# Two-layer transformer trunk: gated FFNs, two attention mixers, gated embeddings

A Trainium2 kernel in Tile, and a series of changes to it. Each change is traced through the code, then its result is given.

The kernel keeps 256 tokens of width 1024 in two resident buffers `h[0]` and `h[1]` of 128 rows each, and runs two layers of FFN, attention mixer, FFN and gated embedding over them. Every weight matrix is loaded by `nc.sync` into a `raw` buffer and split into a rounded high part and a remainder, and TensorE adds the three products of `PASSES` into PSUM banks. `Act.fin` transposes and splits `h[t]` for the next projection, and `inv_rms` forms the inverse root mean square from ScalarE squares and a short chain of [128, 1] steps. `boundary` scales a block's result by that value and adds it to `h[t]`. Buffers rotate through pools with fixed slot counts, and the order between engines comes from the tracked reads and writes of each buffer.

## The inputs

The reference program's inputs, by name, type and shape:

~~~text
x: float32 [1, 256, 1024]
p: float32 [2, 1, 256, 256]
norm_g: float32 [2, 8, 1024]
ffn_wi: float32 [2, 2, 1024, 5632]
ffn_wo: float32 [2, 2, 2816, 1024]
ple_proj: float32 [2, 256, 1024]
ple_gate: float32 [2, 1024, 1024]
a_wqkv: float32 [1, 1024, 4608]
a_wo: float32 [1, 512, 1024]
b_wqkv: float32 [1, 1024, 1536]
b_wo: float32 [1, 1024, 1024]
b_sink: float32 [1, 16]
c_wqkv: float32 [0, 1024, 3072]
c_wo: float32 [0, 1024, 1024]
c_rpb: float32 [0, 16, 15, 31]
~~~

## The kernel

This version passes the check below.

~~~python
from contextlib import ExitStack
import concourse.bass as bass
import concourse.tile as tile
from concourse import mybir
from concourse.masks import make_identity
from concourse._compat import with_exitstack
F32 = mybir.dt.float32
F32R = mybir.dt.float32r
I32 = mybir.dt.int32
AF = mybir.ActivationFunctionType
ALU = mybir.AluOpType
P = 128
D = 1024
KT = D // P
DFF = 2816
NJ = DFF // 256
DH = 64
EPS = 1e-6
PASSES = ((0, 0), (0, 1), (1, 0))
@with_exitstack
def trunk_kernel(ctx, tc, x, p, norm_g, ffn_wi, ffn_wo, ple_proj, ple_gate, a_wqkv, a_wo,
                 b_wqkv, b_wo, b_sink, rope, mask_a, mask_b, out):
    nc = tc.nc
    pool = lambda name, bufs, **kw: ctx.enter_context(tc.tile_pool(name=name, bufs=bufs, **kw))
    const = pool("const", 1)
    stat = pool("stat", 8)
    raws = pool("raws", 4)
    wts = pool("wts", 9)
    hgs = pool("hgs", 1)
    m4 = pool("m4", 11)
    w2 = pool("w2", 12)
    ps_y = pool("ps_y", 4, space=bass.MemoryType.PSUM)
    ps_a = pool("ps_a", 2, space=bass.MemoryType.PSUM)
    ps_t = pool("ps_t", 2, space=bass.MemoryType.PSUM)
    ident = const.tile([P, P], F32, name="ident")
    make_identity(nc, ident)
    h = [const.tile([P, D], F32, name=f"h{t}") for t in range(2)]
    def small():
        return stat.tile([P, 1], F32, name="small", tag="small", bufs=40)
    def w2_tile(shape, dt=F32):
        return w2.tile(shape, dt, name="w2t", tag="w2t")
    def m4_tile(shape, dt=F32):
        return m4.tile(shape, dt, name="m4t", tag="m4t")
    def bank(which, shape=(P, 512)):
        pl = {"y": ps_y, "a": ps_a, "t": ps_t}[which]
        return pl.tile(list(shape), F32, name=f"ps{which}", tag=f"ps{which}")
    def split(dst_hi, dst_lo, src):
        nc.scalar.copy(dst_hi, src)
        nc.vector.tensor_tensor(dst_lo, src, dst_hi.bitcast(F32), ALU.subtract)
    def weight(loads, later=False):
        raw = raws.tile([P, 1024], F32, name="raw", tag="raw")
        w = wts.tile([P, 2, 1024], F32R, name="w", tag="w")
        for dst, src in loads:
            nc.sync.dma_start(dst(raw), src)
        def halves():
            for i in range(0, 1024, 512):
                split(w[:, 0, i:i + 512], w[:, 1, i:i + 512], raw[:, i:i + 512])
            return w
        if later:
            return halves
        split(w[:, 0, :], w[:, 1, :], raw)
        return w
    def weight_kt2(src, c, cols, later=False):
        n = len(cols)
        wd = 512 // n
        v = src[c * 256:(c + 1) * 256, :].rearrange("(kt p) f -> p kt f", p=P)
        return weight([
            (lambda r, i=i: r.rearrange("p (kt f) -> p kt f", kt=2)[:, :, i * wd:(i + 1) * wd],
             v[:, :, c0:c0 + wd]) for i, c0 in enumerate(cols)], later)
    def weight_rows(src, k):
        return weight([(lambda r: r, src[k * P:(k + 1) * P, :])])
    def inv_rms(parts, factor):
        k = 256.0 / (3.0 * factor)
        accs = []
        for a in parts:
            junk = w2_tile([P, 512])
            s = small()
            nc.scalar.activation(junk, a, AF.Square, scale=k / 32.0, accum_out=s)
            accs.append(s)
        v, z0, t0, z1, t1, q, r = [small() for _ in range(7)]
        stt = nc.vector.scalar_tensor_tensor
        nc.vector.tensor_scalar(v, accs[0], accs[1], EPS * k * k, ALU.add, ALU.add)
        nc.vector.tensor_scalar(z0.bitcast(I32), v.bitcast(I32), -0.5, 1597463007.0 - 2.0 ** 31, ALU.mult, ALU.add)
        stt(t0, z0, z0, v, ALU.mult, ALU.mult)
        stt(z1, t0, -3.0, z0, ALU.add, ALU.mult)
        stt(t1, z1, z1, v, ALU.mult, ALU.mult)
        stt(q, t1, -40.0 / 3.0, t1, ALU.add, ALU.mult)
        stt(r, q, 80.0, z1, ALU.add, ALU.mult)
        return r
    def load_g(row):
        gb = const.tile([P, D], F32, name="gb", tag="gb", bufs=2)
        nc.sync.dma_start(gb, norm_g[row // 8, row % 8:row % 8 + 1, :].partition_broadcast(P))
        return gb
    class Act:
        def __init__(self, t, row):
            self.t, self.row, self.T = t, row, None
        def fin(self):
            if self.T is not None:
                return
            t = self.t
            self.T = hgs.tile([P, 2, D], F32R, name=f"hgT{t}", tag=f"hgT{t}")
            for q in range(2):
                pt = bank("t")
                for k in range(4):
                    kk = 4 * q + k
                    nc.tensor.transpose(pt[:, k * P:(k + 1) * P], h[t][:, kk * P:(kk + 1) * P], ident)
                hg = w2_tile([P, 4, P])
                nc.vector.tensor_tensor(hg, pt.rearrange("p (k q) -> p k q", k=4),
                                        gcol[:, 4 * q:4 * q + 4, self.row].unsqueeze(2).broadcast_to([P, 4, P]), ALU.mult)
                qs = slice(q * 512, (q + 1) * 512)
                split(self.T[:, 0, qs], self.T[:, 1, qs], hg.rearrange("p k q -> p (k q)"))
            self.rstd = inv_rms([h[t][:, 0:512], h[t][:, 512:1024]], 1.0)
    def boundary(t, y, gb, factor, row):
        yg = []
        for i in range(2):
            g = w2_tile([P, 512])
            nc.vector.tensor_tensor(g, y[i], gb[:, i * 512:(i + 1) * 512], ALU.mult)
            yg.append(g)
        r = inv_rms(y, factor)
        for i in range(2):
            s = slice(i * 512, (i + 1) * 512)
            nc.vector.scalar_tensor_tensor(h[t][:, s], yg[i], r, h[t][:, s], ALU.mult, ALU.add)
        if row is not None:
            return Act(t, row)
    def lhs(a, hl, k):
        return a.T[:, hl, k * P:(k + 1) * P]
    def nothing():
        pass
    def proj(ps, a, ws, mid=nothing, part=range(4)):
        a.fin()
        for c in part:
            for k in range(2):
                for n, (xh, wh) in enumerate(PASSES):
                    nc.tensor.matmul(ps, lhs(a, xh, 2 * c + k), ws[c][:, wh, k * 512:(k + 1) * 512],
                                     start=(c == 0 and k == 0 and n == 0), stop=(c == 3 and k == 1 and n == 2))
            if c == 1:
                mid()
    def rowprods(y, lhsf, ws, first=True, last=True, tail=2, after=None):
        n = len(ws)
        tail = min(tail, n) if last else 0
        def one(k, half):
            for i, (xh, wh) in enumerate(PASSES):
                nc.tensor.matmul(y[half], lhsf(k, xh), ws[k][:, wh, half * 512:(half + 1) * 512],
                                 start=(first and k == 0 and i == 0), stop=(last and k == n - 1 and i == 2))
        for k in range(n - tail):
            for half in range(2):
                one(k, half)
            if after:
                after(k)
        for half in range(2):
            for k in range(n - tail, n):
                one(k, half)
    def ffn(acts, wi, wo, gb, row, nxt, first=None):
        w1, w2s, sus, uT, y, fps = {}, {}, {}, {}, {}, {}
        if first:
            w1[0] = first
        def f1(t, j, mid=nothing, part=range(4)):
            if j not in w1:
                w1[j] = [weight_kt2(wi, c, (j * 256, DFF + j * 256)) for c in range(4)]
            if 0 in part:
                fps[t] = bank("a")
            ps = fps[t]
            proj(ps, acts[t], w1[j], mid, part)
            if 3 not in part:
                return
            su = w2_tile([P, 2, 256])
            nc.scalar.activation(su[:, 0, :], ps[:, 0:256], AF.Silu, scale=acts[t].rstd)
            nc.vector.scalar_tensor_tensor(su[:, 1, :], ps[:, 256:512], acts[t].rstd, su[:, 0, :],
                                           ALU.mult, ALU.mult)
            sus[t, j] = su
        def tr(t, j):
            su = sus.pop((t, j))
            pt = bank("t")
            for f in range(2):
                nc.tensor.transpose(pt[:, f * P:(f + 1) * P], su[:, 1, f * P:(f + 1) * P], ident)
            u = w2_tile([P, 2, 256], F32R)
            split(u[:, 0, :], u[:, 1, :], pt[:, 0:256])
            uT[t, j] = u
        def f2(t, j):
            if j not in w2s:
                w2s[j] = [weight_rows(wo, 2 * j + f) for f in range(2)]
            if j == 0:
                y[t] = [bank("y") for _ in range(2)]
            u = uT.pop((t, j))
            rowprods(y[t], lambda f, hl: u[:, hl, f * P:(f + 1) * P], w2s[j], j == 0, j == NJ - 1)
        f1(0, 0)
        f1(0, 1, acts[1].fin)
        tr(0, 0)
        f1(1, 0)
        tr(0, 1)
        f2(0, 0)
        f1(1, 1)
        tr(1, 0)
        f2(1, 0)
        for j in range(2, NJ - 1):
            f1(0, j)
            tr(1, j - 1)
            f1(1, j)
            tr(0, j)
            f2(0, j - 1)
            f2(1, j - 1)
        j = NJ - 1
        f1(0, j)
        tr(1, j - 1)
        f2(0, j - 1)
        tr(0, j)
        f1(1, j, part=(0, 1))
        f2(0, j)
        a0 = boundary(0, y[0], gb, 0.5, row)
        f1(1, j, part=(2, 3))
        f2(1, j - 1)
        nxt()
        tr(1, j)
        a0.fin()
        f2(1, j)
        a1 = boundary(1, y[1], gb, 0.5, row)
        return [a0, a1]
    rp = const.tile([P, 2, 32], F32, name="rp")
    def rope_(q, t, nh):
        v = q.rearrange("p (h d) -> p h d", d=DH)
        rt = w2_tile([P, 2, 8, 16])
        cc = rp[:, t, 0:16].unsqueeze(1).broadcast_to([P, nh, 16])
        sn = rp[:, t, 16:24].unsqueeze(1).broadcast_to([P, nh, 8])
        sp = rp[:, t, 24:32].unsqueeze(1).broadcast_to([P, nh, 8])
        a, b = rt[:, 0, 0:nh, :], rt[:, 1, 0:nh, :]
        nc.vector.tensor_tensor(b[:, :, 0:8], v[:, :, 8:16], sn, ALU.mult)
        nc.vector.tensor_tensor(b[:, :, 8:16], v[:, :, 0:8], sp, ALU.mult)
        nc.vector.tensor_tensor(a, v[:, :, 0:16], cc, ALU.mult)
        nc.vector.tensor_tensor(v[:, :, 0:16], a, b, ALU.add)
    def neg_scaled(a):
        r = small()
        nc.vector.tensor_scalar(r, a.rstd, -0.125, None, ALU.mult)
        return r
    def heads_T(src, dst, t, n):
        pt = bank("t")
        for i in range(n):
            nc.tensor.transpose(pt[:, i * P:(i + 1) * P], src[:, i * P:(i + 1) * P], ident)
        nc.scalar.copy(dst, pt[:, 0:n * P].rearrange("p (n q) -> p n q", n=n))
    def pv_out(o_ps, oT, slot):
        split(oT[:, 0, slot, :], oT[:, 1, slot, :], o_ps[:, 0:P])
    def transpose_p(sm_of, kts):
        pt = bank("t")
        for i, a in enumerate(kts):
            nc.tensor.transpose(pt[:, i * P:(i + 1) * P], sm_of(a), ident)
        pT = w2_tile([P, 4, P])
        nc.scalar.copy(pT, pt.rearrange("p (n q) -> p n q", n=4))
        return pT
    def out_proj(t, oTs, ws, y):
        rowprods(y, lambda k, hl: oTs[k // 4][:, hl, k % 4, :], ws)
    def mixer_a(acts, gb, row):
        msk = const.tile([P, 2, 512], F32, name="msk", tag="msk")
        nc.sync.dma_start(msk, mask_a.rearrange("(t p) k -> p t k", p=P))
        ns = {}
        def nscale(t):
            if t not in ns:
                ns[t] = neg_scaled(acts[t])
            return ns[t]
        V = {}
        qT, kT = {}, {}
        pend = []
        def flush():
            while pend:
                pend.pop()()
        def block(kind, g):
            ws = [weight_kt2(a_wqkv[0], c, ((kind * 3 + g) * 512,)) for c in range(4)]
            if kind == 2:
                dst = V[g] = m4_tile([P, 2, 512])
            else:
                dst = (qT, kT)[kind][g] = m4_tile([P, 4, 256])
            def one(t, mid=flush):
                ps = bank("a")
                proj(ps, acts[t], ws, mid)
                if kind == 2:
                    nc.scalar.activation(dst[:, t, :], ps, AF.Copy, scale=acts[t].rstd)
                    return
                q = w2_tile([P, 512])
                nc.scalar.activation(q, ps, AF.Copy, scale=nscale(t) if kind == 0 else acts[t].rstd)
                rope_(q, t, 8)
                pend.append(lambda: heads_T(q, dst[:, :, t * P:(t + 1) * P], t, 4))
            return one
        def scores(t, hd):
            rows = slice(64 * (hd % 2), 64 * (hd % 2) + 64)
            pr = hd // 2
            s = bank("y")
            qs = slice(t * P, (t + 1) * P)
            for g, (c0, ks) in enumerate(((0, slice(0, 256)), (256, qs), (384, qs))):
                n = ks.stop - ks.start
                nc.tensor.matmul(s[:, c0:c0 + n], qT[g][rows, pr, qs], kT[g][rows, pr, ks], start=True, stop=True)
            sm = w2_tile([P, 512])
            mn, den, rd = small(), small(), small()
            nc.vector.tensor_tensor_reduce(sm, s, msk[:, t, :], 1.0, 3e38, ALU.add, ALU.min, accum_out=mn)
            nc.scalar.activation(sm, sm, AF.Exp, scale=-1.0, bias=mn, accum_out=den)
            nc.vector.reciprocal(rd, den)
            nc.vector.tensor_scalar(sm, sm, rd, None, ALU.mult)
            return sm
        oT, o_ps = {}, {}
        pTs = {}
        def trans(t, hd):
            sm = sms.pop((t, hd))
            pTs[t, hd] = transpose_p(lambda i: sm[:, i * P:(i + 1) * P], range(4))
        def values(t, hd):
            pT = pTs.pop((t, hd))
            if hd % 2 == 0:
                o_ps[t] = bank("a")
            rows = slice(64 * (hd % 2), 64 * (hd % 2) + 64)
            for i, (g, kt) in enumerate(((0, 0), (0, 1), (1, t), (2, t))):
                nc.tensor.matmul(o_ps[t][rows, 0:P], V[g][:, kt, hd * DH:(hd + 1) * DH], pT[:, i, :],
                                 start=(i == 0), stop=(i == 3))
            if hd == 0:
                oT[t] = m4_tile([P, 2, 4, P], F32R)
            if hd % 2 == 1:
                pv_out(o_ps[t], oT[t], hd // 2)
        b0 = block(2, 0)
        b0(0)
        b1 = block(2, 1)
        b1(0, acts[1].fin)
        b0(1)
        b1(1)
        for g in range(3):
            for kind in range(2):
                b = block(kind, g)
                b(0)
                b(1)
        b = block(2, 2)
        b(0)
        sms = {}
        units = [(t, hd) for t in range(2) for hd in range(8)]
        def score(n):
            if n < len(units):
                sms[units[n]] = scores(*units[n])
        b(1, lambda: [score(n) for n in range(2)])
        return attend(units, score, trans, values, 2,
                      [lambda k=k: weight_rows(a_wo[0], k) for k in range(4)],
                      lambda t: [oT[t]], gb, row)
    def attend(units, score, trans, values, done, wload, oTs, gb, row):
        ahead = 4
        for n in range(done, ahead):
            score(n)
        trans(*units[0])
        res, ws = [], []
        def finish(t):
            if not ws:
                ws.extend(f() for f in wload)
            y = [bank("y") for _ in range(2)]
            out_proj(t, oTs(t), ws, y)
            res.append(boundary(t, y, gb, 1.0, row))
        for n, u in enumerate(units):
            score(n + ahead)
            if n + 1 < len(units):
                trans(*units[n + 1])
            values(*u)
            if n == 8:
                finish(0)
        res[0].fin()
        finish(1)
        return res
    def mixer_b(acts, gb, row):
        msk = const.tile([P, 2, 512], F32, name="msk", tag="msk")
        nc.sync.dma_start(msk[:, :, 0:256], mask_b.rearrange("(t p) k -> p t k", p=P))
        nsk = const.tile([P, 16], F32, name="nsk")
        nc.sync.dma_start(nsk, b_sink[0:1, :].partition_broadcast(P))
        nc.vector.tensor_scalar(nsk, nsk, -1.0, None, ALU.mult)
        ns = {}
        def nscale(t):
            if t not in ns:
                ns[t] = neg_scaled(acts[t])
            return ns[t]
        V = m4_tile([P, 2, 256])
        kT = m4_tile([P, 2, 256])
        qT = [m4_tile([P, 4, 256]) for _ in range(2)]
        pend = []
        def flush():
            while pend:
                pend.pop()()
        def kv_block():
            ws = [weight_kt2(b_wqkv[0], c, (1024,)) for c in range(4)]
            def one(t, mid=flush):
                ps = bank("a")
                proj(ps, acts[t], ws, mid)
                k = w2_tile([P, 512])
                nc.scalar.activation(k[:, 0:256], ps[:, 0:256], AF.Copy, scale=acts[t].rstd)
                nc.scalar.activation(V[:, t, :], ps[:, 256:512], AF.Copy, scale=acts[t].rstd)
                rope_(k[:, 0:256], t, 4)
                pend.append(lambda: heads_T(k, kT[:, :, t * P:(t + 1) * P], t, 2))
            return one
        def q_block(a):
            ws = [weight_kt2(b_wqkv[0], c, (a * 512,)) for c in range(4)]
            def one(t, mid=flush):
                ps = bank("a")
                proj(ps, acts[t], ws, mid)
                q = w2_tile([P, 512])
                nc.scalar.activation(q.rearrange("p (i u d) -> p u i d", u=2, d=DH),
                                     ps.rearrange("p (u i d) -> p u i d", u=2, d=DH),
                                     AF.Copy, scale=nscale(t))
                rope_(q, t, 8)
                pend.append(lambda: heads_T(q, qT[a][:, :, t * P:(t + 1) * P], t, 4))
            return one
        def scores(t, un):
            a, ih, u = un // 4, un // 2 % 2, un % 2
            s = bank("y")
            sm = w2_tile([P, 2, 257])
            mn = stat.tile([P, 2], F32, name="pair", tag="pair", bufs=12)
            den = stat.tile([P, 2], F32, name="pair", tag="pair", bufs=12)
            rd = stat.tile([P, 2], F32, name="pair", tag="pair", bufs=12)
            rows = slice(64 * u, 64 * u + 64)
            hd0 = 8 * a + 4 * u + 2 * ih
            for i in range(2):
                nc.tensor.matmul(s[:, i * 256:(i + 1) * 256], qT[a][rows, 2 * ih + i, t * P:(t + 1) * P],
                                 kT[rows, a, :], start=True, stop=True)
            nc.vector.tensor_copy(sm[:, :, 256], nsk[:, hd0:hd0 + 2])
            for i in range(2):
                nc.vector.tensor_tensor_reduce(sm[:, i, 0:256], s[:, i * 256:(i + 1) * 256], msk[:, t, 0:256], 1.0,
                                               nsk[:, hd0 + i:hd0 + i + 1], ALU.add, ALU.min,
                                               accum_out=mn[:, i:i + 1])
                nc.scalar.activation(sm[:, i, :], sm[:, i, :], AF.Exp, scale=-1.0, bias=mn[:, i:i + 1],
                                     accum_out=den[:, i:i + 1])
            nc.vector.reciprocal(rd, den)
            for i in range(2):
                nc.vector.tensor_scalar(sm[:, i, 0:256], sm[:, i, 0:256], rd[:, i:i + 1], None, ALU.mult)
            return sm
        oT, o_ps = {}, {}
        pTs = {}
        def trans(t, un):
            sm = sms.pop((t, un))
            pTs[t, un] = transpose_p(lambda n: sm[:, n // 2, (n % 2) * P:(n % 2 + 1) * P], range(4))
        def values(t, un):
            a, ih, u = un // 4, un // 2 % 2, un % 2
            pT = pTs.pop((t, un))
            if u == 0:
                o_ps[t] = bank("a")
            kv = 2 * a + u
            for i in range(2):
                for kt in range(2):
                    nc.tensor.matmul(o_ps[t][64 * u:64 * u + 64, i * P:(i + 1) * P], V[:, kt, kv * DH:(kv + 1) * DH],
                                     pT[:, 2 * i + kt, :], start=(kt == 0), stop=(kt == 1))
            if un % 4 == 0:
                oT[t, a] = m4_tile([P, 2, 4, P], F32R)
            if u == 1:
                o = oT[t, a]
                split(o[:, 0, 2 * ih:2 * ih + 2, :].rearrange("p n q -> p (n q)"),
                      o[:, 1, 2 * ih:2 * ih + 2, :].rearrange("p n q -> p (n q)"), o_ps[t][:, 0:256])
        def wo_pair(k):
            a, i = divmod(k, 4)
            r0 = (8 * a + i) * DH
            return weight([(lambda r, u=u: r[64 * u:64 * u + 64, :], b_wo[0, r0 + 256 * u:r0 + 256 * u + 64, :])
                           for u in range(2)])
        b0 = kv_block()
        b0(0)
        b1 = q_block(0)
        b1(0, acts[1].fin)
        b0(1)
        b1(1)
        b = q_block(1)
        b(0)
        units = [(t, un) for t in range(2) for un in range(8)]
        sms = {}
        def score(n):
            if n < len(units):
                sms[units[n]] = scores(*units[n])
        b(1, lambda: [score(n) for n in range(2)])
        flush()
        return attend(units, score, trans, values, 2, [lambda k=k: wo_pair(k) for k in range(8)],
                      lambda t: [oT[t, 0], oT[t, 1]], gb, row)
    def emb_load(layer):
        pin = w2_tile([P, 2, 256])
        load_tokens([pin[:, t, :] for t in range(2)], p[layer, 0])
        def prep():
            pt = bank("t")
            for k in range(2):
                for t in range(2):
                    c0 = k * 256 + t * P
                    nc.tensor.transpose(pt[:, c0:c0 + P], pin[:, t, k * P:(k + 1) * P], ident)
            pT = m4_tile([P, 2, 512], F32R)
            split(pT[:, 0, :], pT[:, 1, :], pt)
            return pT
        return prep
    def emb(layer, pT):
        ws = [weight_rows(ple_proj[layer], k) for k in range(2)]
        e = []
        for t in range(2):
            ps = [bank("a") for _ in range(2)]
            rowprods(ps, lambda k, hl: pT[:, hl, k * 256 + t * P:k * 256 + (t + 1) * P], ws)
            et = m4_tile([P, D])
            for i in range(2):
                nc.scalar.activation(et[:, i * 512:(i + 1) * 512], ps[i], AF.Copy, scale=0.5)
            e.append(et)
        return e
    def ple(acts, e, layer, gb, row):
        ws, res = [], []
        for t in range(2):
            acts[t].fin()
            if not ws:
                ws = [weight_rows(ple_gate[layer], k) for k in range(8)]
            z = [bank("y") for _ in range(2)]
            if t == 0:
                rowprods(z, lambda k, hl: lhs(acts[0], hl, k), ws,
                         after=lambda k: acts[1].fin() if k == 5 else None)
            else:
                rowprods(z, lambda k, hl: lhs(acts[1], hl, k), ws, tail=2 if row is not None else 8,
                         after=lambda k: res[0].fin() if k == 5 and row is not None else None)
            r = small()
            nc.vector.tensor_scalar(r, acts[t].rstd, 0.5, None, ALU.mult)
            vs = []
            for i in range(2):
                s = slice(i * 512, (i + 1) * 512)
                th = w2_tile([P, 512])
                nc.scalar.activation(th, z[i], AF.Tanh, scale=r)
                nc.vector.scalar_tensor_tensor(e[t][:, s], th, 1.0, e[t][:, s], ALU.add, ALU.mult)
                vs.append(e[t][:, s])
            res.append(boundary(t, vs, gb, 1.0, row))
            if row is None:
                store_tokens(t)
        return res
    def load_tokens(dsts, src):
        v = src.rearrange("(m r) d -> r m d", r=4)
        for t in range(2):
            for s in range(2):
                nc.sync.dma_start(dsts[t][64 * s:64 * s + 64, :], v[2 * t + s])
    def store_tokens(t):
        v = out[0].rearrange("(m r) d -> r m d", r=4)
        for s in range(2):
            nc.sync.dma_start(v[2 * t + s], h[t][64 * s:64 * s + 64, :])
    v = x[0].rearrange("(m r) d -> r m d", r=4)
    for r in range(2):
        nc.sync.dma_start(h[0][64 * r:64 * r + 64, :], v[r])
    gall = m4_tile([16, D])
    nc.sync.dma_start(gall, norm_g.rearrange("l n d -> (l n) d"))
    first = [weight_kt2(ffn_wi[0, 0], c, (0, DFF), later=True) for c in range(4)]
    for r in range(2):
        nc.sync.dma_start(h[1][64 * r:64 * r + 64, :], v[2 + r])
    gcol = const.tile([P, KT, 16], F32, name="gcol")
    pt = bank("t")
    for k in range(KT):
        nc.tensor.transpose(pt[:, 16 * k:16 * k + 16], gall[:, k * P:(k + 1) * P], ident[0:16, 0:16])
    nc.vector.tensor_copy(gcol.rearrange("p k n -> p (k n)"), pt[:, 0:16 * KT])
    acts = [Act(t, 0) for t in range(2)]
    acts[0].fin()
    first = [f() for f in first]
    load_tokens([rp[:, t, :] for t in range(2)], rope)
    for layer in range(2):
        b = 8 * layer
        acts = ffn(acts, ffn_wi[layer, 0], ffn_wo[layer, 0], load_g(b + 1), b + 2, nothing, None if layer else first)
        acts = (mixer_a if layer == 0 else mixer_b)(acts, load_g(b + 3), b + 4)
        box = []
        prep = emb_load(layer)
        acts = ffn(acts, ffn_wi[layer, 1], ffn_wo[layer, 1], load_g(b + 5), b + 6,
                   lambda: box.append(emb(layer, prep())))
        acts = ple(acts, box[0], layer, load_g(b + 7), b + 8 if layer == 0 else None)
_INS = ['x', 'p', 'norm_g', 'ffn_wi', 'ffn_wo', 'ple_proj', 'ple_gate', 'a_wqkv', 'a_wo', 'b_wqkv', 'b_wo', 'b_sink']
_OUT = (1, 256, 1024)
def _tables():
    import numpy as np
    n = 256
    pos = np.arange(n, dtype=np.float32)
    inv = np.float32(500000.0) ** (-np.arange(0, 16, 2, dtype=np.float32) / np.float32(16))
    ang = pos[:, None] * inv[None, :].astype(np.float32)
    c, s = np.cos(ang).astype(np.float32), np.sin(ang).astype(np.float32)
    rope = np.concatenate([c, c, -s, s], axis=1)
    order = np.concatenate([np.arange(r, n, 4) for r in range(4)])
    rel = order[None, :] - order[:, None]
    big = np.float32(1e30)
    zero = np.float32(0.0)
    own = np.stack([np.arange(128) + 128 * (i // 128) for i in range(n)])
    orel = np.take_along_axis(rel, own, axis=1)
    ma = np.concatenate([
        np.where(np.abs(rel) <= 64, zero, big),
        np.where((orel % 4 == 0) & (np.abs(orel) <= 256), zero, big),
        np.where((orel % 16 == 0) & (np.abs(orel) <= 1024), zero, big)], axis=1).astype(np.float32)
    mb = np.where(np.abs(rel) <= 128, zero, big).astype(np.float32)
    return {"rope": rope, "mask_a": ma, "mask_b": mb}
def kernel(**inputs):
    import numpy as _np
    import concourse.bacc as _bacc
    import concourse.tile as _tile
    from concourse.bass_utils import run_bass_kernel_spmd as _run
    nc = _bacc.Bacc("TRN2", target_bir_lowering=False, num_devices=1)
    arrays, args = {}, []
    for name, a in [(n, inputs[n]) for n in _INS] + list(_tables().items()):
        a = _np.ascontiguousarray(a)
        arrays[f"in_{name}_dram"] = a
        args.append(nc.dram_tensor(f"in_{name}_dram", a.shape, mybir.dt.from_np(a.dtype), kind="ExternalInput").ap())
    args.append(nc.dram_tensor("out_dram", _OUT, F32, kind="ExternalOutput").ap())
    with _tile.TileContext(nc) as tc:
        trunk_kernel(tc, *args)
    r = _run(nc, [arrays], core_ids=[0])
    return r.results[0]["out_dram"]
~~~

## The check

Each version is built for the chip and then run in the instruction-level simulator with its race detector on. The run must end, and the outputs must be finite and agree with the reference within bounds. A version can fail by a data race (a PSUM bank conflict among them), a semaphore race, a deadlock, NaN or inf, wrong values, a read of memory that it has not written, or a refusal by the build. The simulator fills memory that was never written with NaN and refuses most reads of bytes that still belong to an earlier tile. Tile gives a tile its slot at its first write; tiles of one tag take their slots in the order in which the code first writes them, while other ready work may be reordered; a deadlock over slots is found when the kernel is built.

## Change 1, to the kernel above

~~~diff
--- before.py
+++ after.py
@@ -478,11 +478,15 @@
         ws = [weight_rows(ple_proj[layer], k) for k in range(2)]
         e = []
         for t in range(2):
-            ps = [bank("a") for _ in range(2)]
-            rowprods(ps, lambda k, hl: pT[:, hl, k * 256 + t * P:k * 256 + (t + 1) * P], ws)
             et = m4_tile([P, D])
             for i in range(2):
-                nc.scalar.activation(et[:, i * 512:(i + 1) * 512], ps[i], AF.Copy, scale=0.5)
+                ps = bank("a")
+                for k in range(2):
+                    for n, (xh, wh) in enumerate(PASSES):
+                        nc.tensor.matmul(ps, pT[:, xh, k * 256 + t * P:k * 256 + (t + 1) * P],
+                                         ws[k][:, wh, i * 512:(i + 1) * 512],
+                                         start=(k == 0 and n == 0), stop=(k == 1 and n == 2))
+                nc.scalar.activation(et[:, i * 512:(i + 1) * 512], ps, AF.Copy, scale=0.5)
             e.append(et)
         return e
     def ple(acts, e, layer, gb, row):
@@ -518,13 +522,16 @@
                 nc.sync.dma_start(dsts[t][64 * s:64 * s + 64, :], v[2 * t + s])
     def store_tokens(t):
         v = out[0].rearrange("(m r) d -> r m d", r=4)
-        for s in range(2):
-            nc.sync.dma_start(v[2 * t + s], h[t][64 * s:64 * s + 64, :])
+        for i in range(2):
+            for s in range(2):
+                c = slice(i * 512, (i + 1) * 512)
+                nc.sync.dma_start(v[2 * t + s][:, c], h[t][64 * s:64 * s + 64, c])
     v = x[0].rearrange("(m r) d -> r m d", r=4)
-    for r in range(2):
-        nc.sync.dma_start(h[0][64 * r:64 * r + 64, :], v[r])
     gall = m4_tile([16, D])
     nc.sync.dma_start(gall, norm_g.rearrange("l n d -> (l n) d"))
+    for i in range(2):
+        for r in range(2):
+            nc.sync.dma_start(h[0][64 * r:64 * r + 64, i * 512:(i + 1) * 512], v[r][:, i * 512:(i + 1) * 512])
     first = [weight_kt2(ffn_wi[0, 0], c, (0, DFF), later=True) for c in range(4)]
     for r in range(2):
         nc.sync.dma_start(h[1][64 * r:64 * r + 64, :], v[2 + r])
~~~

This change makes `emb` fill and drain one `bank("a")` per column half, and splits the stores in `store_tokens` and the load of `h[0]`, now after `gall`, into column halves. Two things are to be checked: whether each `ps` in `emb` accumulates all six products between its `start` and `stop` before it is read, and whether the split transfers cover every element of `h[0]` and `out` in the right order.

Each `ps` is a [128, 512] fp32 bank, 2 KiB per partition. For one `t` and `i`, `k` takes two values and `PASSES` three, so six matmuls write it; `start` is true only at `k == 0 and n == 0`, `stop` only at `k == 1 and n == 2`. The PSUM page of the Trainium skill has a group's first matmul reset the bank's written bits and the others add. The activation into half `i` of `et` is issued after the sixth and reads what all six write, so it waits for them. `ps_a` has two slots; a third bank waits only for the first bank's activation, which stands earlier. The place holds.

The load makes four transfers of 64 by 512, which fill 128 by 1024 of `h[0]` before the transposes in `fin` read it. The stores make eight, 262,144 elements, all of `out`. Rows `64 * s:64 * s + 64` of `h[t]` go to `v[2 * t + s]`, the stride-4 rows they were loaded from. `store_tokens(t)` follows `boundary`, and each store half reads one of its two 512-column writes. Both places hold.

Verdict: it passes the check.

Result: the version passed the check.

## Change 2, to the kernel above

~~~diff
--- before.py
+++ after.py
@@ -78,14 +78,14 @@
             nc.scalar.activation(junk, a, AF.Square, scale=k / 32.0, accum_out=s)
             accs.append(s)
         v, z0, t0, z1, t1, q, r = [small() for _ in range(7)]
-        stt = nc.vector.scalar_tensor_tensor
-        nc.vector.tensor_scalar(v, accs[0], accs[1], EPS * k * k, ALU.add, ALU.add)
-        nc.vector.tensor_scalar(z0.bitcast(I32), v.bitcast(I32), -0.5, 1597463007.0 - 2.0 ** 31, ALU.mult, ALU.add)
-        stt(t0, z0, z0, v, ALU.mult, ALU.mult)
-        stt(z1, t0, -3.0, z0, ALU.add, ALU.mult)
-        stt(t1, z1, z1, v, ALU.mult, ALU.mult)
-        stt(q, t1, -40.0 / 3.0, t1, ALU.add, ALU.mult)
-        stt(r, q, 80.0, z1, ALU.add, ALU.mult)
+        ts = nc.gpsimd.tensor_scalar
+        ts(v, accs[0], accs[1], EPS * k * k, ALU.add, ALU.add)
+        ts(z0.bitcast(I32), v.bitcast(I32), -0.5, 1597463007.0 - 2.0 ** 31, ALU.mult, ALU.add)
+        ts(t0, z0, z0, v, ALU.mult, ALU.mult)
+        ts(z1, t0, -3.0, z0, ALU.add, ALU.mult)
+        ts(t1, z1, z1, v, ALU.mult, ALU.mult)
+        ts(q, t1, -40.0 / 3.0, t1, ALU.add, ALU.mult)
+        ts(r, q, 80.0, z1, ALU.add, ALU.mult)
         return r
     def load_g(row):
         gb = const.tile([P, D], F32, name="gb", tag="gb", bufs=2)
@@ -93,7 +93,7 @@
         return gb
     class Act:
         def __init__(self, t, row):
-            self.t, self.row, self.T = t, row, None
+            self.t, self.row, self.T, self._rstd = t, row, None, None
         def fin(self):
             if self.T is not None:
                 return
~~~

This change issues the seven small steps of `inv_rms` after the squares as `nc.gpsimd.tensor_scalar`, and adds an unused field `_rstd` to `Act`. Two things are to be checked: whether `tensor_scalar` with `[P, 1]` operands such as `z0` and `v` computes what `scalar_tensor_tensor` computed, and whether the `I32` step that forms `z0` from the bits of `v` gives a valid starting value on GpSimd.

`tensor_scalar` computes (input op0 first scalar) op1 second scalar, and a [P, 1] scalar gives one value per partition. Every tile here comes from `small()` and is one column wide, so a per-partition scalar and an elementwise operand are the same value. `ts(t0, z0, z0, v, ALU.mult, ALU.mult)` gives z0*z0*v, `ts(z1, t0, -3.0, z0, ALU.add, ALU.mult)` gives (t0 - 3)*z0, and the `t1`, `q` and `r` lines follow the same form. The operands lie in SBUF; `Square` on ScalarE still does the PSUM reads, which GpSimd could not do. The first place holds.

The `I32` step multiplies the bits of `v` by -0.5 and adds -550020641. The GPSIMD page of the Trainium skill states that its ordinary elementwise path computes in fp32, which is VectorE's arithmetic too. The bits of a positive finite `v` lie below 2139095040, so the result stays between -1.62e9 and -5.5e8, inside int32, and the rounding shifts it by less than 2**8, a small part of a 2**23 mantissa. `z0` is a valid negative estimate of 1/sqrt(v), and the two refinement steps follow it. Both places hold.

Verdict: it passes the check.

Result: the version passed the check.

## Change 3, on top of change 1

~~~diff
--- before.py
+++ after.py
@@ -16,6 +16,8 @@
 NJ = DFF // 256
 DH = 64
 EPS = 1e-6
+LO = 512
+WARM = 9
 PASSES = ((0, 0), (0, 1), (1, 0))
 @with_exitstack
 def trunk_kernel(ctx, tc, x, p, norm_g, ffn_wi, ffn_wo, ple_proj, ple_gate, a_wqkv, a_wo,
@@ -58,7 +60,9 @@
             return w
         if later:
             return halves
-        split(w[:, 0, :], w[:, 1, :], raw)
+        nc.scalar.copy(w[:, 0, :], raw)
+        for i in range(0, 1024, LO):
+            nc.vector.tensor_tensor(w[:, 1, i:i + LO], raw[:, i:i + LO], w[:, 0, i:i + LO].bitcast(F32), ALU.subtract)
         return w
     def weight_kt2(src, c, cols, later=False):
         n = len(cols)
@@ -78,9 +82,9 @@
             nc.scalar.activation(junk, a, AF.Square, scale=k / 32.0, accum_out=s)
             accs.append(s)
         v, z0, t0, z1, t1, q, r = [small() for _ in range(7)]
-        stt = nc.vector.scalar_tensor_tensor
-        nc.vector.tensor_scalar(v, accs[0], accs[1], EPS * k * k, ALU.add, ALU.add)
-        nc.vector.tensor_scalar(z0.bitcast(I32), v.bitcast(I32), -0.5, 1597463007.0 - 2.0 ** 31, ALU.mult, ALU.add)
+        stt = nc.gpsimd.scalar_tensor_tensor
+        nc.gpsimd.tensor_scalar(v, accs[0], accs[1], EPS * k * k, ALU.add, ALU.add)
+        nc.gpsimd.tensor_scalar(z0.bitcast(I32), v.bitcast(I32), -0.5, 1597463007.0 - 2.0 ** 31, ALU.mult, ALU.add)
         stt(t0, z0, z0, v, ALU.mult, ALU.mult)
         stt(z1, t0, -3.0, z0, ALU.add, ALU.mult)
         stt(t1, z1, z1, v, ALU.mult, ALU.mult)
@@ -93,7 +97,7 @@
         return gb
     class Act:
         def __init__(self, t, row):
-            self.t, self.row, self.T = t, row, None
+            self.t, self.row, self.T, self._rstd = t, row, None, None
         def fin(self):
             if self.T is not None:
                 return
@@ -536,21 +540,31 @@
     for r in range(2):
         nc.sync.dma_start(h[1][64 * r:64 * r + 64, :], v[2 + r])
     gcol = const.tile([P, KT, 16], F32, name="gcol")
-    pt = bank("t")
-    for k in range(KT):
-        nc.tensor.transpose(pt[:, 16 * k:16 * k + 16], gall[:, k * P:(k + 1) * P], ident[0:16, 0:16])
-    nc.vector.tensor_copy(gcol.rearrange("p k n -> p (k n)"), pt[:, 0:16 * KT])
     acts = [Act(t, 0) for t in range(2)]
-    acts[0].fin()
-    first = [f() for f in first]
-    load_tokens([rp[:, t, :] for t in range(2)], rope)
+    E = mybir.EngineType
+    start = ExitStack()
+    start.enter_context(tc.manual_schedule(engines={E.PE}))
+    with tc.manual_schedule(engines={E.DVE, E.Activation}):
+        warm = small()
+        nc.vector.memset(warm, 0.0)
+        nc.scalar.activation(warm, warm, AF.Silu)
+        pw = bank("a")
+        for i in range(WARM):
+            nc.tensor.matmul(pw[:, 0:P], ident, ident, start=True, stop=True)
+        pt = bank("t")
+        for k in range(KT):
+            nc.tensor.transpose(pt[:, 16 * k:16 * k + 16], gall[:, k * P:(k + 1) * P], ident[0:16, 0:16])
+        nc.vector.tensor_copy(gcol.rearrange("p k n -> p (k n)"), pt[:, 0:16 * KT])
+        acts[0].fin()
+        first = [f() for f in first]
+        acts[0].rstd
     for layer in range(2):
         b = 8 * layer
-        acts = ffn(acts, ffn_wi[layer, 0], ffn_wo[layer, 0], load_g(b + 1), b + 2, nothing, None if layer else first)
+        acts = ffn(acts, ffn_wi[layer, 0], ffn_wo[layer, 0], b + 1, b + 2, nothing, None if layer else (first, start))
         acts = (mixer_a if layer == 0 else mixer_b)(acts, load_g(b + 3), b + 4)
         box = []
         prep = emb_load(layer)
-        acts = ffn(acts, ffn_wi[layer, 1], ffn_wo[layer, 1], load_g(b + 5), b + 6,
+        acts = ffn(acts, ffn_wi[layer, 1], ffn_wo[layer, 1], b + 5, b + 6,
                    lambda: box.append(emb(layer, prep())))
         acts = ple(acts, box[0], layer, load_g(b + 7), b + 8 if layer == 0 else None)
 _INS = ['x', 'p', 'norm_g', 'ffn_wi', 'ffn_wo', 'ple_proj', 'ple_gate', 'a_wqkv', 'a_wo', 'b_wqkv', 'b_wo', 'b_sink']
~~~

This change moves the `inv_rms` chain to `nc.gpsimd`, splits weights with one copy and two subtractions, rewrites the start with `manual_schedule` and warm-up matmuls, and alters the arguments to `ffn`. Two things are to be checked: whether `ffn` and `boundary` can use a row number as `gb` and the pair `(first, start)` as `first`, and whether `rp` is written before `rope_` reads it.

`ffn` stores `w1[0] = first`, and `proj` reads `ws[c][:, wh, k * 512:(k + 1) * 512]`. With the pair, `ws[0]` is a Python list of four weights, which takes no such index. `boundary` slices `gb[:, i * 512:(i + 1) * 512]`, and `gb` is now the integer `b + 1`. Neither argument can be used. The diff also deletes `load_tokens([rp[:, t, :] for t in range(2)], rope)`, while `rope_` still reads `rp[:, t, 0:16]`, so unwritten memory would be read.

All three faults lie in or behind the `for layer in range(2):` loop. Ahead of it, the start block calls `acts[0].fin()`, which ends in `inv_rms`. There the two `nc.gpsimd.tensor_scalar` lines form `v` and `z0`, and `stt` is now `nc.gpsimd.scalar_tensor_tensor`. That operation exists on VectorE alone, and the compiler takes it on no other engine.

`stt(t0, z0, z0, v, ALU.mult, ALU.mult)` is the first of five such lines. It is issued before `ffn` is ever called, so the build stops there and no program exists to run.

Verdict: the build refuses it.

Result: the version was refused by the build.

~~~text
ValueError: I-179: Engine Pool is invalid for TensorScalarPtr instruction. Must be DVE. A scalar_tensor_tensor runs only on the Vector engine (DVE), and the compiler refuses the program. Use nc.vector.scalar_tensor_tensor
  line 605, in kernel: trunk_kernel(tc, *args)
  line 558, in trunk_kernel: acts[0].fin()
  line 116, in fin: self.rstd = inv_rms([h[t][:, 0:512], h[t][:, 512:1024]], 1.0)
  line 88, in inv_rms: stt(t0, z0, z0, v, ALU.mult, ALU.mult)
~~~

## Change 4, to the kernel above

~~~diff
--- before.py
+++ after.py
@@ -16,6 +16,8 @@
 NJ = DFF // 256
 DH = 64
 EPS = 1e-6
+LO = 512
+WARM = 9
 PASSES = ((0, 0), (0, 1), (1, 0))
 @with_exitstack
 def trunk_kernel(ctx, tc, x, p, norm_g, ffn_wi, ffn_wo, ple_proj, ple_gate, a_wqkv, a_wo,
@@ -58,7 +60,9 @@
             return w
         if later:
             return halves
-        split(w[:, 0, :], w[:, 1, :], raw)
+        nc.scalar.copy(w[:, 0, :], raw)
+        for i in range(0, 1024, LO):
+            nc.vector.tensor_tensor(w[:, 1, i:i + LO], raw[:, i:i + LO], w[:, 0, i:i + LO].bitcast(F32), ALU.subtract)
         return w
     def weight_kt2(src, c, cols, later=False):
         n = len(cols)
~~~

This change replaces the full-width `split` in `weight` by one full-width scalar copy and two subtractions of `LO` columns, and defines `LO` and an unused `WARM`. Two things are to be checked: whether the two subtractions together write all 1024 columns of `w[:, 1, :]` from matching columns of `raw` and `w[:, 0, :]`, and whether each subtraction is ordered after the copy and before the slot of `raw` is reused.

`nc.scalar.copy(w[:, 0, :], raw)` writes all 1024 columns of the high part. The loop `range(0, 1024, LO)` with `LO` at 512 gives `i` the values 0 and 512, so the subtractions write columns 0 to 511 and 512 to 1023 of `w[:, 1, :]`. Each takes `raw[:, i:i + LO]` minus `w[:, 0, i:i + LO].bitcast(F32)`, the same columns in all three operands, and the bitcast keeps four bytes per element. Both inputs start at partition 0. No column is missed or paired with another, so the first place holds.

The copy writes what both subtractions read, and this read after write makes VectorE wait for ScalarE. `raw` has four slots under one tag; the load that takes a slot again waits for every access to the old buffer, here the copy and both subtractions. These need only their own loads and a slot of `w`, whose first write is still the copy, so the order of first writes is that of the kernel above and no new circle closes. `WARM` reaches no instruction. Both places hold.

Verdict: it passes the check.

Result: the version passed the check.
